# A change to a kernel

A Trainium2 kernel in Tile. Each change is traced through the code before it is run; then its result is given, and at the end why.

## The inputs

From the reference program:

~~~python
D_MODEL = 1024
BATCH = 1
SEQ = 512
DEPTH = 1
N_MEM = 256
RMS_EPS = 1e-6
GN_EPS = 1e-5
ATT_HEADS = 8
ATT_HEAD_DIM = 64
ATT_WIDTH = ATT_HEADS * ATT_HEAD_DIM
ROT_DIM = ATT_HEAD_DIM // 4
ROPE_THETA = 500000.0
DILATED_PATTERNS = ((128, 1), (512, 4), (2048, 16))
RET_HEADS = 4
RET_HEAD_DIM = 128
RET_WIDTH = RET_HEADS * RET_HEAD_DIM
RET_CHUNK = 128
RET_ROPE_THETA = 10000.0
MIX_WIDTH = ATT_WIDTH + RET_WIDTH
IN_PROJ_WIDTH = 3 * ATT_WIDTH + 4 * RET_WIDTH
XATT_HEADS = 4
XATT_HEAD_DIM = D_MODEL // XATT_HEADS
FFN_HIDDEN = -(-(8 * D_MODEL) // (3 * 256)) * 256
DEPTH_2 = 2
HEAD_DIM = 64
LRU_WIDTH = D_MODEL // 2
LRU_BLOCKS = LRU_WIDTH // HEAD_DIM
SB_HEADS = D_MODEL // 256
FOX_HEADS = D_MODEL // 256
SB_WIDTH = SB_HEADS * HEAD_DIM
FOX_WIDTH = FOX_HEADS * HEAD_DIM
D_MIX = LRU_WIDTH + SB_WIDTH + FOX_WIDTH
CONV_WIDTH = 4
LRU_C = 8.0
D_FF = 2816
Q_BLOCK = 128
N_SUB = 3
EPS = 1e-6
N_IN = sum(SPLIT_SIZES)
_drawn_inputs = setup_inputs
def setup_inputs(seed=0):
    out = dict(first_inputs(seed))
    for name, value in second_inputs(seed + 1).items():
        if name != "x":
            out[name + "_2"] = value
    return out
def setup_inputs(seed=0):
    import zlib
    import numpy as np
    out = dict(_drawn_inputs(seed))
    spreads = {}
    factors = {'b_ada_2': 2.966,
     'b_fgate_2': 47.184,
     'conv_b_2': 5.288,
     'b_rgate_2': 63.413,
     'b_igate_2': 24.999,
     'g_qk_2': 5.613}
    for name, (base, spread) in spreads.items():
        noise = np.random.default_rng([zlib.crc32(name.encode()), seed]).standard_normal(out[name].shape)
        drawn = base * np.exp(spread * noise) if base else spread * noise
        out[name] = __import__('jax').numpy.asarray(drawn.astype(out[name].dtype))
    for name, factor in factors.items():
        out[name] = (out[name] * factor).astype(out[name].dtype)
    return out
~~~

## The kernel

This version passes the check below. Parts that the changes do not touch are left out, as marked.

~~~python
import math
from contextlib import ExitStack
import numpy as np
import concourse.bass as bass
import concourse.tile as tile
from concourse import mybir
F32 = mybir.dt.float32
F32R = mybir.dt.float32r
BF = mybir.dt.bfloat16
I32 = mybir.dt.int32
AF = mybir.ActivationFunctionType
OP = mybir.AluOpType
# ... lines 13 to 36 left out
def _pack_down(w):
    parts = []
    for k0, n in SLABS:
        ws = w[k0 * 128:(k0 + n) * 128]
        if n == 9:
            parts.append(_pack_t(ws[8 * 128:]).transpose(1, 0, 2).reshape(1, 128, 1024))
            parts.append(_pack_t(ws[:8 * 128]))
        else:
            parts.append(_pack_4(ws))
    return np.concatenate(parts, 0)
def _rope_table(rot, theta):
    inv = np.float32(theta) ** (-(np.arange(0, rot, 2, dtype=np.float32) / np.float32(rot)))
# ... lines 49 to 78 left out
def _pack(i):
# ... lines 80 to 97 left out
    wi, wv, wf, bd, wo = [], [], [], [], []
    for l in range(2):
        w = f["w_in_2"][l]
        wi.append(_pack_t(w[:, :1536]))
        vv = np.concatenate([w[:, 1536:1792], w[:, 2304:2560], w[:, 1792:2304]], 1)
        wv.append(_pack_tok(vv))
        wf.append(_pack_t(np.pad(w[:, 2560:2564], ((0, 0), (0, 124))))[0])
        b = np.zeros((128, 2, 4, 128), np.float32)
        for q, nm in enumerate(("w_rgate_2", "w_igate_2")):
# ... lines 107 to 109 left out
        bd.append(b.reshape(128, 1024))
        w = f["w_out_2"][l]
        wo.append(np.stack([_pack_4(w[:512]), _pack_4(w[512:])]))
    a["m_t"], a["m_v"], a["m_f"] = np.stack(wi), np.stack(wv), np.stack(wf)
    a["m_bd"], a["m_o"] = np.stack(bd), np.stack(wo)
    vec = np.zeros((128, NV), np.float32)
    def put(name, v):
        o, n = VEC[name]
        vec[:, o:o + n] = v
    for k in ("pre_mix_g", "post_mix_g", "pre_mem_g", "post_mem_g", "mem_norm_g", "pre_ffn_g",
              "post_ffn_g", "attn_gn_g", "ret_gn_g"):
        put(k, _cols(f[k][0]))
    for l in range(2):
        put(f"b_ada{l}", _cols(f["b_ada_2"][l]))
        put(f"g_norm{l}", _cols(f["g_norm_2"][l]))
        put(f"conv_w{l}", _cols(f["conv_w_2"][l]))
        put(f"conv_b{l}", _cols(f["conv_b_2"][l]))
        put(f"b_r{l}", _cols(f["b_rgate_2"][l]))
        put(f"b_i{l}", _cols(f["b_igate_2"][l]))
        put(f"lam{l}", _cols(f["lru_lambda_2"][l]))
        for q, nm in enumerate(("g_q", "g_k")):
            put(f"{nm}{l}", np.concatenate([f["g_qk_2"][l, q]] * 2)[:, None])
        put(f"g_mix{l}", _cols(f["g_mix_out_2"][l]))
        put(f"b_f{l}", np.broadcast_to(f["b_fgate_2"][l], (128, 4)))
    a["vec"] = vec
    a["t_dil"], a["t_dec"], a["t_ra"], a["t_rr"] = _tables()
    return {k: np.ascontiguousarray(v) for k, v in a.items()}
def _dve(n):
    return 0.3 + n / 960.0
def _act(n):
    return 0.4 + n / 1400.0
def _pe(n, passes=4):
    return passes * max(n, 64) / 2400.0
T = dict(early0=4, early1=4, fox_tail=1.09, fox=1.0, plain0=2.6, post0=2.25, plain1=4.41,
# ... lines 144 to 150 stand in the diff
    def __init__(self, us):
        self.us = us
class Stream:
    def __init__(self, gen, ready):
        self.gen, self.ready, self.done = gen, ready, False
class Flow:
    def __init__(self):
        self.t, self.streams = 0.0, []
    def spawn(self, gen, delay=0.0):
        s = Stream(gen, self.t + delay)
        self.streams.append(s)
        return s
    def _step(self, force=False):
        for s in self.streams:
            if s.ready <= self.t:
                break
        else:
            if not force or not self.streams:
                return False
            s = min(self.streams, key=lambda q: q.ready)
            self.t = s.ready
        try:
            r = next(s.gen)
        except StopIteration:
            s.done = True
            self.streams.remove(s)
            return True
        if isinstance(r, Wait):
            s.ready = self.t + r.us
        elif isinstance(r, Stream):
# ... lines 181 to 185 left out
    def run(self, main):
        for r in main:
            if isinstance(r, Stream):
                while not r.done:
                    self._step(True)
            elif isinstance(r, Wait):
                end = self.t + r.us
                while self.t < end and self._step():
# ... lines 194 to 197 left out
            while self._step():
                pass
        while self.streams:
            self._step(True)
def _joined(streams):
    for s in streams:
        while s is not None and not s.done:
# ... lines 205 to 209 left out
class Core:
    def __init__(self, ctx, tc, I, out):
        self.tc, self.nc, self.I, self.out = tc, tc.nc, I, out
        self.cp = ctx.enter_context(tc.tile_pool(name="const", bufs=1))
        self.wp = ctx.enter_context(tc.tile_pool(name="weights", bufs=1))
        self.ap = ctx.enter_context(tc.tile_pool(name="acts", bufs=1))
        self.tp = ctx.enter_context(tc.tile_pool(name="small", bufs=1))
        self.pp = ctx.enter_context(tc.tile_pool(name="psum", bufs=1, space=PSUM))
        self.n = 0
        self.flow = Flow()
# ... lines 220 to 223 left out
    def act(self, name, dt=F32):
        return self.ap.tile([128, S], dt, tag="a", bufs=43, name=self.nm(name))
    def rot(self, name, dt=F32):
        return self.ap.tile([128, S], dt, tag="r", bufs=12, name=self.nm(name))
# ... lines 228 to 233 left out
    def ps(self, tag, name):
        return self.pp.tile([128, S], F32, tag=tag, bufs={"mm": 3, "x": 5}[tag], name=self.nm(name))
# ... lines 236 to 241 left out
    def weights(self, src, e=None):
# ... lines 243 to 247 left out
        raw = self.wp.tile([128, 1024], F32, tag="raw", bufs=3, name=self.nm("wr"))
        nc.sync.dma_start(raw, src)
        hi = self.wp.tile([128, 1024], F32R, tag="hi", bufs=6, name=self.nm("wh"))
        nc.scalar.activation(hi, raw, AF.Copy)
        lo = self.wp.tile([128, 1024], F32R, tag="lo", bufs=6, name=self.nm("wl"))
        (e or nc.vector).tensor_tensor(lo, raw, hi.bitcast(F32), op=OP.subtract)
        return hi, lo
    def mm3(self, ps, ah, al, bh, bl, start, stop):
        mm = self.nc.tensor.matmul
        mm(ps, ah, bh, start=start, stop=False)
        mm(ps, ah, bl, start=False, stop=False)
        mm(ps, al, bh, start=False, stop=stop)
        return _pe(ps.shape[-1], 3)
    def dense_t(self, srcs, X, evac, ahead=0):
        def one(ps, w, sl, ks=range(NK)):
            for k in ks:
                c = slice(k * 128, k * 128 + 128)
                yield self.mm3(ps[:, sl], w[0][:, c], w[1][:, c], X[k][0][:, sl], X[k][1][:, sl],
                               k == 0, k == NK - 1)
        ws, pss = [], []
        for i in range(ahead):
            ws.append(self.weights(srcs[i]))
            pss.append(self.ps("mm" if i < 3 else "x", "mm"))
        for hf in range(2 if ahead else 0):
            yield from _joined([X.made[hf]])
            sl, early = slice(hf * 256, hf * 256 + 256), (T["early0"], T["early1"])[hf]
            for k in range(early):
                for i in range(ahead):
                    yield from one(pss[i], ws[i], sl, (k,))
            for i in range(ahead):
                yield from one(pss[i], ws[i], sl, range(early, NK))
# ... lines 279 to 287 left out
    def dense_tok(self, srcs, X, evac, nt=4, xs=None, e=None):
        first = isinstance(srcs[0], tuple)
        ws = [src if isinstance(src, tuple) else self.weights(src, e) for src in srcs]
        waiting = []
        for t0 in range(0, nt, 2):
# ... lines 293 to 295 left out
            for k in range(NK):
                w = ws[k // 2]
                cs = slice(k % 2 * 512, k % 2 * 512 + 512)
                for i in range(2):
                    sl = slice((t0 + i) * 128, (t0 + i) * 128 + 128)
                    xh, xl = xs(k, sl) if xs else (X[k][0][:, sl], X[k][1][:, sl])
                    yield self.mm3(pss[i], xh, xl, w[0][:, cs], w[1][:, cs], k == 0, k == NK - 1)
            waiting += [(t0, pss)]
            while waiting and not (first and t0 == 0):
# ... lines 305 to 309 left out
    def slab4(self, srcs, X, evac, halves=None, e=None, made=None):
        ws = []
        def mul(ps, m, sl, ks=range(4)):
            w = ws[m // 2]
            for k in ks:
                c = slice((m % 2) * 512 + k * 128, (m % 2) * 512 + k * 128 + 128)
                yield self.mm3(ps, w[0][:, c], w[1][:, c], X[k][0][:, sl], X[k][1][:, sl], k == 0,
                               k == 3)
        if halves is None:
            for m in range(NK):
                if m % 2 == 0:
                    ws.append(self.weights(srcs[m // 2], e))
                ps = self.ps("mm", "sl")
# ... lines 323 to 327 left out
        for hf in range(2):
            if made:
                yield from made(hf)
            sl, pss = slice(hf * 256, hf * 256 + 256), {}
            for m in range(NK):
                pss[m] = self.ps("x" if m % 2 else "mm", "slh")[:, :256]
                late = 3 if hf == 0 and m < 3 else 4
                yield from mul(pss[m], m, sl, range(late))
                if m < 2 and late < 4:
                    continue
                for i in sorted(pss):
                    yield from mul(pss[i], i, sl, range(late, 4))
                    evac(i, pss.pop(i), hf * 256, 256)
            halves(hf)
    def rsqrt(self, src, n, scale, eps):
        nc = self.nc
        m, y = (self.tiny(q, n) for q in ("rs_m", "rs_y"))
        nc.vector.tensor_scalar(m, src, scale, eps, op0=OP.mult, op1=OP.add)
        nc.gpsimd.tensor_tensor(y, m, self.power[:, :n], op=OP.pow)
        return y
    def cols(self, accs, ncol, scale, out):
        ms = self.ps("x", "ms")
        for j in range(ncol):
            for i, acc in enumerate(accs):
# ... lines 352 to 354 left out
        out.append(self.rsqrt(ms[:, :ncol], ncol, scale, RMS_EPS))
    def spread(self, accs, ncol, scale, out):
        y = []
        yield from self.cols(accs, ncol, scale, y)
        yield Wait(T["rsqrt"])
        bc = self.ps("x", "bc")
        for j in range(ncol):
            self.nc.tensor.matmul(bc[:, j * 128:j * 128 + 128],
                                  y[0][:, j:j + 1].to_broadcast([128, 128]), self.ident, start=True,
                                  stop=True)
        out.append(bc[:, :ncol * 128])
        yield 0.22 * ncol
    def square_sum(self, accs, src, mk, add=True):
        nc = self.nc
        sq = mk("sq")
        sq = sq[:, :src.shape[-1]]
        nc.scalar.activation(sq, src, AF.Square)
        if add and accs:
            acc = mk("acc")[:, :src.shape[-1]]
            nc.gpsimd.tensor_tensor(acc, accs.pop(), sq, op=OP.add)
            sq = acc
        accs.append(sq)
    def new_h(self):
        return [(self.act("hh", F32R), self.act("hl", F32R)) for _ in range(NK)]
    def split_scaled(self, src, g, hi, lo):
        self.nc.scalar.activation(hi, src, AF.Copy, scale=g)
        self.nc.vector.scalar_tensor_tensor(lo, src, g, hi.bitcast(F32), op0=OP.mult,
                                            op1=OP.subtract)
    def gain_half(self, hf, m, g, H):
        sl = slice(hf * 256, hf * 256 + 256)
        self.split_scaled(self.X[m][:, sl], g(m), H[m][0][:, sl], H[m][1][:, sl])
    def norm_half(self, hf, bc, g, shift, H):
        nc = self.nc
        sl = slice(hf * 256, hf * 256 + 256)
        for m in range(NK):
            yield Wait(T["norm"])
            t = self.half("hn")
            nc.vector.scalar_tensor_tensor(t, self.X[m][:, sl], g(m), bc, op0=OP.mult, op1=OP.mult)
            hi, lo = H[m][0][:, sl], H[m][1][:, sl]
# ... lines 394 to 397 left out
            else:
                if m % 2:
                    nc.scalar.activation(t, t, AF.Identity, bias=shift(m))
                    nc.scalar.activation(hi, t, AF.Copy)
                    e.tensor_tensor(lo, t, hi.bitcast(F32), op=OP.subtract)
                else:
                    nc.scalar.activation(hi, t, AF.Identity, bias=shift(m))
                    e.scalar_tensor_tensor(lo, t, shift(m), hi.bitcast(F32), op0=OP.add,
                                           op1=OP.subtract)
    def end_plain(self, srcs, X, gate, nxt, H, made=None):
        nc = self.nc
        sums = []
        def evac(m, ps, o, n):
            x = self.X[m][:, o:o + n]
            nc.vector.scalar_tensor_tensor(x, ps, gate(m), x, op0=OP.mult, op1=OP.add)
            if nxt:
                self.square_sum(sums, x, self.half, m)
            else:
                nc.sync.dma_start(self.out[o // 256, m], x)
        def norm(hf, accs):
            bc = []
            yield from self.spread(accs, 2, 1.0 / D, bc)
            yield from self.norm_half(hf, bc[0], nxt[0], nxt[1], H)
        def half(hf):
            if nxt:
                H.made[hf] = self.flow.spawn(norm(hf, list(sums)), T[f"plain{hf}"])
                sums.clear()
        if nxt:
            H += self.new_h()
        yield from self.slab4(srcs, X, evac, half, made=made)
    def end_post(self, srcs, X, Y, gpost, nxt, H, apart=None, made=None):
        nc = self.nc
        sums = []
        def evac(m, ps, o, n):
            y = Y[m][:, o:o + n]
            nc.vector.tensor_tensor(y, ps, y, op=OP.add)
            self.square_sum(sums, y, self.half, o == 0 or m % 4)
        def norm(hf, accs):
            sl = slice(hf * 256, hf * 256 + 256)
            bc, sums2 = [], []
            yield from self.spread(accs, 2, 1.0 / D, bc)
            for m in range(NK):
                yield Wait(T["post"])
                x, y = self.X[m][:, sl], Y[m][:, sl]
                nc.vector.scalar_tensor_tensor(y, y, self.vec(gpost, m), bc[0], op0=OP.mult,
                                               op1=OP.mult)
                (nc.gpsimd if m % 2 else nc.vector).tensor_tensor(x, x, y, op=OP.add)
                if apart:
                    self.gain_half(hf, m, nxt[0], H)
                else:
                    self.square_sum(sums2, x, self.rot, m % 4)
            if apart:
                for m in range(NK):
                    self.square_sum(sums2, self.X[m][:, sl], self.half)
                H.scaled[hf] = self.flow.spawn(apart(hf, sums2), T["apart"])
            else:
                yield Wait(T["squares"])
                bc = []
                yield from self.spread(sums2, 2, 1.0 / D, bc)
                yield from self.norm_half(hf, bc[0], nxt[0], nxt[1], H)
        def half(hf):
            H.made[hf] = self.flow.spawn(norm(hf, list(sums)), T[f"post{hf}"])
            sums.clear()
        H += self.new_h()
        yield from self.slab4(srcs, X, evac, half, made=made)
# ... lines 463 to 467 left out
    def rows_wide(self, hf, accs):
# ... lines 469 to 471 left out
        yield from self.spread(accs, 2, 1.0 / D, bc)
        self.nc.scalar.copy(self.wide[:, hf * 256:hf * 256 + 256], bc[0])
    def ffn(self, gu, dn, H, acc_evac, end):
        nc = self.nc
        hid, gate = {}, {}
        def evac(j0):
            def f(i, ps):
                j = j0 + i // 2
                if i % 2 == 0 and H.scaled[0]:
                    t = gate[j] = self.rot("sg")
# ... lines 482 to 484 left out
                elif i % 2 == 0:
                    gate[j] = self.rot("sg")
# ... lines 487 to 496 left out
        for s, (k0, n) in enumerate(SLABS):
# ... lines 498 to 513 left out
    def y_evac(self, Y):
        def f(s, m, ps):
# ... lines 516 to 518 left out
            else:
                self.nc.vector.tensor_tensor(Y[m], ps, Y[m], op=OP.add)
        return f
    def x_evac(self, gate):
        def f(s, m, ps):
            self.nc.vector.scalar_tensor_tensor(self.X[m], ps, gate(m), self.X[m], op0=OP.mult,
                                                op1=OP.add)
# ... lines 526 to 531 left out
    def flip(self, blocks):
        ps = self.ps("x", "tp")
        for j, b in enumerate(blocks):
            self.nc.tensor.transpose(ps[:, j * 128:j * 128 + 128], b, self.ident)
        return ps[:, :len(blocks) * 128]
    def turn(self, src, name, out, done=None):
        for p in range(4):
# ... lines 539 to 544 left out
            out.append(o)
            yield 0.24
        src.clear()
    def setup(self):
        nc, I = self.nc, self.I
# ... lines 550 to 568 left out
        self.G = self.cp.tile([128, 48], F32, name="G")
# ... lines 570 to 595 left out
    def first_norm(self, g, H, first):
        H += self.new_h()
        def rows(hf):
            sums = []
            for m in range(NK):
                self.square_sum(sums, self.X[m][:, hf * 256:hf * 256 + 256], self.half, m % 4)
            yield Wait(4.0)
            yield from self.rows_apart(hf, sums)
# ... lines 604 to 610 left out
        for q in range(4):
            self.load_x(0, q)
            if q % 2 == 0:
                ws.append(self.weights(first[q // 2]))
        for m in range(NK):
            self.gain_half(0, m, g, H)
        H.scaled[0] = self.flow.spawn(rows(0), T["first0"])
        H.made[1] = self.flow.spawn(made())
        H.scaled[1] = self.flow.spawn(rows(1), T["first1"])
        return ws
    def ada(self):
        nc, I = self.nc, self.I
# ... lines 623 to 625 left out
        for l in range(2):
            ml, g = self.mod[:, l * 72:l * 72 + 72], self.vec(f"g_norm{l}", 0, 24)
            for j in range(3):
                for i in range(j * 24, j * 24 + 24):
                    w = self.wp.tile([128, 1024], F32, tag="raw", bufs=3, name=self.nm("ada"))
                    self.tc.keep_in_program_order(nc.sync.dma_start(w, I["w_ada"][l, i]))
                    nc.vector.tensor_tensor_reduce(out=w, in0=w, in1=c, scale=1.0, scalar=0.0,
                                                   op0=OP.mult, op1=OP.add,
                                                   accum_out=ml[:, i:i + 1])
# ... lines 635 to 637 left out
                nc.vector.tensor_tensor(mj, mj, self.vec(f"b_ada{l}", c0, 24), op=OP.add)
                nc.vector.scalar_tensor_tensor(self.G[:, o:o + 8], mj[:, 8:16], 1.0,
                                               g[:, j * 8:j * 8 + 8], op0=OP.add, op1=OP.mult)
                nc.vector.tensor_scalar(self.gate[:, o:o + 8], mj[:, 16:24], 1.0,
                                        1.0 if j == 1 else 0.5, op0=OP.add, op1=OP.mult)
    def modulated(self, n):
        while next(self.beside, 6) < n:
            pass
    def nxt2(self, l, j):
        return (lambda m: self.G[:, l * 24 + j * 8 + m:l * 24 + j * 8 + m + 1],
# ... lines 648 to 656 left out
    def mixer1(self, H, H2, first):
        nc, I, rs1, flow = self.nc, self.I, self.rs1, self.flow
# ... lines 659 to 661 left out
        def keep(dst, name, func=AF.Copy):
            def f(t, ps):
                dst[t] = self.act(name)
                nc.scalar.activation(dst[t], ps, func, scale=rs1[t])
            return f
        rr = [self.const(I["t_rr"][i], "rr") for i in range(2)]
        def rope_r(dst):
            def f(t, ps):
                a, b, q0 = self.act("rq"), self.rot("rb"), self.rot("rq0")
                nc.scalar.activation(q0, ps, AF.Copy, scale=rs1[t])
# ... lines 672 to 676 left out
                nc.gpsimd.tensor_tensor(a, a, b, op=OP.add)
# ... lines 678 to 681 left out
        flow.spawn(self.turn(q, "rqT", rqT), T["rope"])
        yield from group(4, rope_r(k))
        turned = flow.spawn(self.turn(k, "rkT", rkT), T["rope_k"])
# ... lines 685 to 690 left out
        def retain(hf):
            n0 = hf * 256
            rt = [self.rot("rt") for _ in range(2)]
            for hp in range(2):
                O = self.ps("x", "RO")
                for hh in range(2):
                    h = 2 * hp + hh
                    P_ = {}
                    for m in range(2 * hf + 2):
# ... lines 700 to 708 left out
                        yield _pe(w)
                    yield Wait(T["ret_e"])
                    for nt in range(2):
                        nn = n0 + nt * 128
                        last = 2 * hf + nt
                        oc = slice(hh * 256 + nt * 128, hh * 256 + nt * 128 + 128)
                        for m in range(last + 1):
                            e, a = P_[m]
                            nc.tensor.matmul(O[:, oc], e[:, nn - a:nn - a + 128],
                                             rv[m][:, h * 128:h * 128 + 128], start=m == 0,
                                             stop=m == last)
                        yield _pe(128) * (last + 1)
# ... lines 721 to 729 left out
                for hh in range(2):
                    h = 2 * hp + hh
                    for nt in range(2):
# ... lines 733 to 735 left out
                        nc.scalar.activation(z, O[:, i * 128:i * 128 + 128], AF.Identity,
                                             scale=rs[:, i:i + 1], bias=nb[:, i:i + 1])
                        nc.gpsimd.tensor_tensor(z, z, rg[2 * hf + nt][:, c], op=OP.mult)
            yield Wait(T["ret_gn"])
# ... lines 740 to 748 left out
        kept = flow.spawn(retention(), T["ret"])
# ... lines 750 to 752 left out
        def rope_a(dst):
            def f(t, ps):
                q = self.act("aq")
                nc.scalar.activation(q, ps, AF.Copy, scale=rs1[t])
# ... lines 757 to 765 left out
                nc.vector.tensor_tensor(v, a, b, op=OP.add)
# ... lines 767 to 770 left out
        flow.spawn(self.turn(q, "aqT", qT), T["aq"])
        yield from group(1, rope_a(k))
        turned = flow.spawn(self.turn(k, "akT", kT), T["ak"])
# ... lines 774 to 781 left out
        def turn_half(hf, tiles):
            yield from _joined(tiles)
            yield Wait(T["dil_turn"])
            sl = slice(hf * 256, hf * 256 + 256)
            for p in range(4):
                ps = self.flip([toks[2 * hf + i][:, p * 128:p * 128 + 128] for i in range(2)])
                self.split_scaled(ps, self.vec("attn_gn_g", p), AT[p][0][:, sl], AT[p][1][:, sl])
                yield 0.12
        opened = {}
        tiles = self.heads([lambda t=t: self.dilated(t, qT, kT, v, dil, toks, opened)
                            for t in range(4)], T["dil"], opened)
        for hf in range(2):
            halves.append(flow.spawn(turn_half(hf, tiles[2 * hf:2 * hf + 2]), 1.0))
# ... lines 795 to 800 left out
    def heads(self, makers, delay, opened=None, top=None):
        out = []
        def chain(i):
            if i and opened is None:
                yield from _joined([out[i - 1]])
            elif i:
                yield from _joined(out[:i - 1])
                at = i - 1 if top is None else top - (i - 1)
                while at not in opened or opened[at] > self.flow.t:
                    yield Wait(0.5)
            yield from makers[i]()
        for i in range(len(makers)):
            out.append(self.flow.spawn(chain(i), delay))
        return out
    def dilated(self, t, qT, kT, v, dil, toks, opened):
# ... lines 816 to 820 left out
        def score(h):
# ... lines 822 to 825 left out
            e = es[h] = self.rot("e")
            nc.vector.tensor_tensor_reduce(out=e[:, :n], in0=sc[:, :n], in1=dil[:, (3 - t) * 128:],
                                           scale=-0.125, scalar=3.0e38, op0=OP.add, op1=OP.min,
                                           accum_out=nb[:, h:h + 1])
            nc.scalar.activation(e[:, :n], e[:, :n], AF.Exp, scale=-1.0, bias=nb[:, h:h + 1],
                                 accum_out=l[:, h:h + 1])
            return _pe(n)
        def turn(h):
            e = es.pop(h)
            pt = self.flip([e[:, j * 128:j * 128 + 128] for j in range(t + 1)])
            pts[h] = self.rot("pT")
# ... lines 837 to 844 left out
        yield from self.pipeline(8, score, turn, weigh, _dve(n) + _act(n) + T["dil_1"],
                                 _act(n) + T["dil_2"],
                                 lambda: opened.update({t: self.flow.t}))
        yield Wait(T["dil_tail"])
        sq = self.rot("osq")
        nc.scalar.activation(sq, O, AF.Square)
        ss, l2 = self.tiny("ss", 8), self.tiny("l2", 8)
        nc.vector.tensor_reduce(ss, sq.rearrange("p (h d) -> p h d", d=64), axis=AX.X, op=OP.add)
        nc.vector.scalar_tensor_tensor(l2, l, 64.0 * RMS_EPS, l, op0=OP.mult, op1=OP.mult)
        nc.vector.tensor_tensor(ss, ss, l2, op=OP.add)
        rs = self.rsqrt(ss, 8, 1.0 / 64, 0.0)
        yield Wait(T["dil_end"])
        a = toks[t] = self.rot("a")
# ... lines 858 to 860 left out
    def pipeline(self, n, first, second, third, lat1, lat2, opened=lambda: None):
        flow = self.flow
        r2, r3 = {}, {}
        i = [0, 0, 0]
        while i[2] < n:
            if i[2] < i[1] and r3[i[2]] <= flow.t:
                yield third(i[2])
                i[2] += 1
            elif i[1] < i[0] and i[1] - i[2] < 2 and r2[i[1]] <= flow.t:
                c = second(i[1])
                r3[i[1]] = flow.t + c + lat2
                i[1] += 1
                yield c
            elif i[0] < n and i[0] - i[1] < 2:
                c = first(i[0])
                r2[i[0]] = flow.t + c + lat1
                i[0] += 1
                if i[0] == n:
                    opened()
                yield c
            else:
                nxt = [r3[i[2]]] if i[2] < i[1] else []
                if i[1] < i[0] and i[1] - i[2] < 2:
                    nxt.append(r2[i[1]])
                yield Wait(max(min(nxt) - flow.t, 0.01))
    def mem_rows(self):
        nc, I = self.nc, self.I
        xm, sums = [], []
        for i in range(4):
            x = self.rot("mx")
            nc.sync.dma_start(x, I["mem"][:, i * 512:i * 512 + 512])
            xm.append(x)
            for j in range(2):
                self.square_sum(sums, x[:, j * 256:j * 256 + 256], self.half)
        self.M = []
        def rows():
            out = []
            yield from self.spread(sums, 2, 1.0 / D, out)
            for i in range(4):
                hi, lo = self.act("mh", F32R), self.act("ml", F32R)
                for j in range(2):
                    m, sl = 2 * i + j, slice(j * 256, j * 256 + 256)
                    t = self.half("mn")
                    nc.vector.scalar_tensor_tensor(t, xm[i][:, sl], self.vec("mem_norm_g", m),
                                                   out[0], op0=OP.mult, op1=OP.mult)
                    nc.scalar.activation(hi[:, sl], t, AF.Copy)
                    nc.vector.tensor_tensor(lo[:, sl], t, hi[:, sl].bitcast(F32), op=OP.subtract)
                    self.M.append((hi[:, sl], lo[:, sl]))
        self.mem_made = self.flow.spawn(rows(), T["mem"])
    def mem_kv(self):
        nc, I, M = self.nc, self.I, self.M
        yield self.mem_made
        self.K = []
        for i in range(8):
# ... lines 915 to 922 left out
            self.K.append(kt[:, i % 2 * 256:i % 2 * 256 + 256])
            nc.scalar.activation(self.K[i], ps[:, :256], AF.Copy)
        self.Vm = {}
        for g in range(2):
# ... lines 927 to 930 left out
            yield from self.dense_tok([I["w_v"][4 * g + c] for c in range(4)], None, keep, nt=2,
                                      xs=lambda k, sl: (M[k][0][:, sl], M[k][1][:, sl]))
    def cross(self, H, H2):
        nc, I, rs1, flow = self.nc, self.I, self.rs1, self.flow
# ... lines 935 to 944 left out
        def head(h):
            ex = []
            for tp in range(2):
                sc = self.ps("x", "CS")
                for tt in range(2):
# ... lines 950 to 954 left out
                    yield 2 * _pe(256)
# ... lines 956 to 958 left out
                e = self.rot("ce")
                for tt in range(2):
                    sl, r = slice(tt * 256, tt * 256 + 256), rs16[2 * tp + tt]
                    b = mx[:, tt:tt + 1]
                    nc.vector.scalar_tensor_tensor(b, b, -1.0, r, op0=OP.mult, op1=OP.mult)
                    nc.scalar.activation(e[:, sl], sc[:, sl], AF.Exp, scale=r, bias=b,
                                         accum_out=l[:, tt:tt + 1])
                nc.vector.reciprocal(l, l)
                for tt in range(2):
                    sl = slice(tt * 256, tt * 256 + 256)
                    nc.vector.tensor_scalar(e[:, sl], e[:, sl], l[:, tt:tt + 1], None, op0=OP.mult)
                ex.append(e)
            yield Wait(T["mem_e"])
            pT = []
            for j in range(2):
                ps = self.flip([ex[t // 2][:, t % 2 * 256 + j * 128:t % 2 * 256 + j * 128 + 128]
                                for t in range(4)])
                o = self.rot("cp")
                self.copy(j, o, ps)
                pT.append(o)
                yield 0.24
            yield Wait(T["mem_p"])
            for f in range(2):
# ... lines 982 to 991 left out
                yield 2 * _pe(512)
        W = I["w_q"]
        done = []
        yield from self.dense_t([W[i] for i in range(4)], H, keep(0), 4)
        for h in range(4):
            if h > 1:
                yield from self.dense_t([W[2 * h + i] for i in (0, 1)], H, keep(2 * h))
            done.append(flow.spawn(head(h), T["mem_q"]))
# ... lines 1000 to 1005 left out
    def log1p(self, e, n):
        nc = self.nc
        s, s2, p = self.tiny("lp_s", n), self.tiny("lp_q", n), self.tiny("lp_p", n)
        nc.vector.tensor_scalar(s, e, 2.0, None, op0=OP.add)
# ... lines 1010 to 1012 left out
        nc.vector.tensor_scalar(p, s2, 2.0 / 17, 2.0 / 15, op0=OP.mult, op1=OP.add)
        for d in (13, 11, 9, 7, 5, 3, 1):
            nc.vector.tensor_tensor(p, p, s2, op=OP.mult)
            nc.vector.tensor_scalar(p, p, 2.0 / d, None, op0=OP.add)
        nc.vector.tensor_tensor(p, p, s, op=OP.mult)
        return p
    def neg_log_sigmoid(self, y, n):
        nc = self.nc
        e, r = self.tiny("ls_e", n), self.tiny("ls_r", n)
        nc.scalar.activation(e, y, AF.Abs)
        nc.scalar.activation(e, e, AF.Exp, scale=-1.0)
        p = self.log1p(e, n)
        nc.vector.tensor_scalar(r, y, -1.0, 0.0, op0=OP.mult, op1=OP.max)
        nc.vector.tensor_tensor(r, r, p, op=OP.add)
        return r
    def load_table(self, number):
        nc = self.nc
        return self.tc.keep_in_program_order(nc.scalar.add_instruction(mybir.InstLoadActFuncSet(
            act_func_set_id=number, name=nc.get_next_instruction_name(),
            engine=mybir.EngineType.Activation, ins=[], outs=[])))
    def lru_consts(self):
        nc = self.nc
        self.a4, self.hb = [], []
        for l in range(2):
            sp = self.neg_log_sigmoid(self.vec(f"lam{l}", 0, 4), 4)
            a4, hb = (self.cp.tile([128, 8], F32, name=f"{q}{l}") for q in ("a4", "hb"))
            nc.vector.tensor_scalar(a4[:, :4], sp, 4.0, None, op0=OP.mult)
            nc.vector.tensor_scalar(a4[:, 4:], sp, -4.0, None, op0=OP.mult)
            for q, b in enumerate(("b_r", "b_i")):
                nc.vector.tensor_scalar(hb[:, q * 4:q * 4 + 4], self.vec(f"{b}{l}", 0, 4), 0.5, None,
                                        op0=OP.mult)
# ... lines 1044 to 1050 stand in the diff
            nc.sync.dma_start(bd[q], I["m_bd"][l][:, q * 512:q * 512 + 512])
        a4, hb = self.a4[l], self.hb[l]
        U, R, G = [], [], []
        for m in range(4):
            while len(LX) <= m:
# ... lines 1056 to 1097 stand in the diff
                                               op0=OP.mult, op1=OP.mult)
                hi, lo = HL[m][0][:, sl], HL[m][1][:, sl]
                nc.scalar.activation(hi, t, AF.Copy)
                nc.vector.tensor_tensor(lo, t, hi.bitcast(F32), op=OP.subtract)
        yield Wait(T["lru_sum"])
        yield from norm(0)
        opened["half"] = flow.t
        yield from norm(1)
    def mixer2(self, l, H, H2):
        nc, I, flow = self.nc, self.I, self.flow
        Q, K, v = {}, {}, {}
        fT = self.rot("fT")
        def entry(i, ps):
            if i == 4:
                nc.scalar.activation(fT[:4], ps[:4], AF.Copy)
                return
            d = self.act("sqk")
            if i < 2:
                nc.scalar.activation(d, ps, AF.Copy, scale=0.125)
                Q[i] = d
            else:
                nc.vector.tensor_copy(d, ps)
                K[i - 2] = d
        yield from self.dense_t([I["m_t"][l, 8 + i] for i in range(4)] + [I["m_f"][l]], H, entry, 5)
        self.calm = False
        self.table = self.load_table(6)
        fqk, FT, squares = {}, [], {}
        def qk(t, ps):
            o, sq = self.act("fqk"), self.rot("fsq")
            fqk[t] = o
            nc.scalar.activation(o, ps, AF.Copy)
            nc.scalar.activation(sq, o, AF.Square)
            if t % 2 == 0:
                squares[t] = self.tiny("fss", 16)
            ss = squares[t - t % 2]
            nc.vector.tensor_reduce(ss[:, t % 2 * 8:t % 2 * 8 + 8],
                                    sq.rearrange("p (h d) -> p h d", d=64), axis=AX.X, op=OP.add)
            if t % 2:
                rs = self.rsqrt(ss, 16, 1.0 / 64, RMS_EPS)
                for i in range(2):
                    oh = fqk[t - 1 + i].rearrange("p (h d) -> p h d", d=64)
# ... lines 1139 to 1142 left out
        def scaled(p, o, ps):
            if p < 2:
                nc.scalar.activation(o, ps, AF.Copy, scale=g8)
# ... lines 1146 to 1148 left out
        def gates():
# ... lines 1150 to 1154 left out
            nc.vector.tensor_tensor(fy.rearrange("p (t h) -> p t h", t=4),
                                    fp[:, :16].rearrange("p (t h) -> p t h", t=4),
                                    self.vec(f"b_f{l}", 0, 4)[:, None, :].to_broadcast([128, 4, 4]),
                                    op=OP.add)
            nlf = self.neg_log_sigmoid(fy, 16)
            yield 0.2
            yield Wait(T["gate_f"])
# ... lines 1162 to 1168 left out
            yield Wait(T["gate_s"])
            for h in range(4):
# ... lines 1171 to 1175 left out
                o = self.act("fb")
                nc.scalar.activation(o, ps, AF.Copy)
                FB.append(o)
                yield 4 * _pe(128)
        gated = flow.spawn(gates(), 4.0)
        YT = {}
        def new_y(*ks):
            YT.update((k, (self.act("yh", F32R), self.act("yl", F32R))) for k in ks)
        def scores(q, k, p, t, mask):
            n = t * 128 + 128
            rows, scs = [slice(0, 64), slice(64, 128)], [self.ps("x", "S2") for _ in range(2)]
            for r, sc in zip(rows, scs):
                nc.tensor.matmul(sc[:, :n], q[p][r, t * 128:n], k[p][r, :n], start=True, stop=False)
            for u in range(2):
                for r, sc in zip(rows, scs):
                    nc.tensor.matmul(sc[:, n - 128:n], self.identb[r, u], mask[r, u], start=False,
                                     stop=u == 1)
            return [sc[:, :n] for sc in scs]
        def turn(e, h, t):
            n = t * 128 + 128
            pt = self.flip([e[:, j * 128:j * 128 + 128] for j in range(t + 1)])
            pT = self.rot("pT2")
            self.copy(h, pT[:, :n], pt)
            return pT
        def weigh(pT, h, t, O, v0):
            for j in range(t + 1):
                nc.tensor.matmul(O[:, h * 64:h * 64 + 64], pT[:, j * 128:j * 128 + 128],
                                 v[j][:, v0 + h * 64:v0 + h * 64 + 64], start=j == 0, stop=j == t)
# ... lines 1204 to 1215 stand in the diff
            for p in range(2):
                self.split_scaled(ps[:, p * 128:p * 128 + 128], self.vec(f"g_mix{l}", 4 + y0 + p),
                                  YT[y0 + p][0][:, sl], YT[y0 + p][1][:, sl])
            yield 0.12
        ends = {}
        def fox(t):
            n = t * 128 + 128
            yield from _joined([turned, gated])
            while len(v) <= t:
                yield Wait(0.5)
            m, b, lsum = self.tiny("fm", 4), self.tiny("fb", 4), self.tiny("fl", 4)
            O = self.ps("x", "FO")
            nf = NF[:, t * 4:t * 4 + 4]
            es, pts, scs = {}, {}, {}
            def score(h):
                if h % 2 == 0:
                    scs[h], scs[h + 1] = scores(FT[:2], FT[2:], h // 2, t, self.mask["le"])
                sc = scs.pop(h)
                e = es[h] = self.rot("fe")
                nc.vector.tensor_tensor_reduce(out=e[:, :n], in0=sc, in1=FB[h][:, :n], scale=1.0,
                                               scalar=-3.0e38, op0=OP.add, op1=OP.max,
                                               accum_out=m[:, h:h + 1])
                c = slice(h, h + 1)
                nc.vector.tensor_tensor(b[:, c], nf[:, c], m[:, c], op=OP.subtract)
                nc.vector.tensor_tensor(b[:, c], b[:, c], nf[:, c], op=OP.subtract)
                nc.scalar.activation(e[:, :n], e[:, :n], AF.Exp, bias=b[:, c],
                                     accum_out=lsum[:, c])
                return 0.0 if h % 2 else _pe(n) + 0.2
            def second(h):
                pts[h] = turn(es.pop(h), h, t)
                return 0.06 * (t + 1)
            yield from self.pipeline(4, score, second, lambda h: weigh(pts.pop(h), h, t, O, 256),
                                     _dve(n) + _act(n) + T["fox_1"], _act(n) + T["fox_2"])
            yield Wait(T["fox_tail"])
            rl = self.tiny("frl", 4)
            nc.vector.reciprocal(rl, lsum)
            o = self.half("fo")
            nc.vector.tensor_tensor(o.rearrange("p (h d) -> p h d", d=64),
                                    O[:, :256].rearrange("p (h d) -> p h d", d=64),
                                    rl[:, :, None].to_broadcast([128, 4, 64]), op=OP.mult)
            ends[2, t] = flow.spawn(finish(o, t, 2))
        def stick(t):
            n = t * 128 + 128
            Z, L = [], []
            while self.table is None:
                yield Wait(0.5)
            for h in range(4):
                if h % 2 == 0:
                    scs = scores(Q, K, h // 2, t, self.mask["lt"])
                sc = scs[h % 2]
                z = self.rot("z")
                z, a = (z[:, :n], z[:, 256:256 + n]) if t < 2 else (z[:, :n], self.rot("ab")[:, :n])
                nc.vector.tensor_copy(z, sc)
                with self.tc.issue_after(self.table.ins):
                    nc.scalar.activation(a, sc, AF.Abs)
                    nc.scalar.activation(a, a, AF.Exp, scale=-1.0)
                Z.append(z), L.append(a)
                if h % 2:
                    yield _pe(n) + 0.2
            one = self.ones1.to_broadcast([128, n])
            for h in range(4):
                nc.scalar.activation(L[h], L[h], AF.Ln, bias=1.0)
                nc.vector.scalar_tensor_tensor(L[h], Z[h], 0.0, L[h], op0=OP.max, op1=OP.add)
                nc.vector.tensor_tensor_scan(L[h][:, ::-1], one, L[h][:, ::-1], 0.0,
                                             op0=OP.mult, op1=OP.add)
# ... lines 1281 to 1286 stand in the diff
            while len(v) <= t:
                yield Wait(0.5)
            O = self.ps("x", "SO")
            pts = {}
            def second(h):
                pts[h] = turn(Z[h], h, t)
                return 0.06 * (t + 1)
            yield from self.pipeline(4, lambda h: 0.0, second, lambda h: weigh(pts.pop(h), h, t, O, 0),
                                     0.0, _act(n) + T["stick_2"])
            Z.clear()
            ends[0, t] = flow.spawn(finish(O[:, :256], t, 0))
        opened = {}
        new_y(0, 1)
        sticks = self.heads([lambda t=t: stick(t) for t in (3, 2, 1, 0)], T["stick"], opened, 3)
        def keep(t, ps):
            v[t] = self.act("v2")
            self.copy(t, v[t], ps)
        yield from self.dense_tok([I["m_v"][l, c] for c in range(4)], H, keep, e=nc.gpsimd)
        yield from self.dense_tok([I["m_v"][l, 4 + c] for c in range(4)], H, qk)
        turned = flow.spawn(self.turn(fqk, "fT", FT, scaled), T["fqk"])
        new_y(2, 3)
        foxes = self.heads([lambda t=t: fox(t) for t in (3, 2, 1, 0)], T["fox"])
        LX, LG, HL = {}, {}, []
        cw = lambda j, m: self.vec(f"conv_w{l}", j * 4 + m)
        def lru_in(i, ps):
            if i < 4:
                u = self.act("lx")
                nc.vector.tensor_scalar(u, ps, cw(3, i), self.vec(f"conv_b{l}", i), op0=OP.mult,
                                        op1=OP.add)
                for d in (1, 2, 3):
                    nc.vector.scalar_tensor_tensor(u[:, d:], ps[:, :S - d], cw(3 - d, i), u[:, d:],
                                                   op0=OP.mult, op1=OP.add)
                LX[i] = u
            else:
                LG[i - 4] = self.act("lgg")
                self.copy(i, LG[i - 4], ps)
        lru = flow.spawn(self.lru(l, LX, LG, HL, opened), 1.0)
        yield from self.dense_t([I["m_t"][l, i] for i in range(8)], H, lru_in)
        H.clear()
        gate = self.gate2(l, 1)
        def ev(m, ps, o, n):
            nc.vector.scalar_tensor_tensor(self.X[m], ps, gate(m), self.X[m], op0=OP.mult, op1=OP.add)
        yield from _joined(sticks + foxes)
        yield from _joined(list(ends.values()))
        yield from self.slab4(I["m_o"][l, 1], [YT[k] for k in range(4)], ev, e=nc.gpsimd)
        YT.clear()
        def made(hf):
            if hf == 0:
                while "half" not in opened:
                    yield Wait(0.5)
            else:
                yield from _joined([lru])
        self.modulated(3 * l + 3)
        yield from self.end_plain(I["m_o"][l, 0], HL, gate, self.nxt2(l, 2), H2, made)
    def program(self, stop):
        I = self.I
        self.setup()
        H, Hn = Rows(), Rows()
        ws = self.first_norm(self.nxt1("pre_mix_g")[0], H, [I["w_in"][12 + c] for c in range(2)])
        yield from self.mixer1(H, Hn, ws)
        self.beside = self.ada()
        H, Hn = Hn, Rows()
        if stop == 1:
            return
        yield from self.cross(H, Hn)
        H, Hn = Hn, Rows()
        if stop == 2:
            return
        Y = {}
# ... lines 1356 to 1382 left out
    def run(self, stop=99):
        with self.tc.manual_schedule(engines={mybir.EngineType.PE}):
            self.flow.run(self.program(stop))
# ... lines 1386 to 1390 left out
def _launch(arrays, stop=99):
    import concourse.bacc as bacc
    nc = bacc.Bacc("TRN2", target_bir_lowering=False, num_devices=1)
    I, feed = {}, {}
    for k, v in arrays.items():
        feed[f"in_{k}_dram"] = v
        I[k] = nc.dram_tensor(f"in_{k}_dram", v.shape, mybir.dt.from_np(v.dtype),
# ... lines 1398 to 1409 left out
~~~

## The check

Each version is built for the chip and then run in the instruction-level simulator with its race detector on. The run must end, and the outputs must be finite and agree with the reference within bounds. A version can fail by a data race, a semaphore race, a deadlock, NaN or inf, wrong values, a read of memory that it has not written, or a refusal by the build. The simulator fills memory that was never written with NaN and refuses most reads of bytes that still belong to an earlier tile. Tile gives a tile its slot at its first write; tiles of one tag take their slots in the order in which the code first writes them, while other ready work may be reordered; a deadlock over slots is found when the kernel is built.

## Change 1, to the kernel above

~~~diff
--- before.py
+++ after.py
@@ -144,7 +144,7 @@
          post1=4.2, dil_tail=1.5, dil_end=5.0, dil_turn=2.3, rsqrt=3.51, norm=0.6, post=0.38,
          apart=8.0, squares=4.73, rope=10.0, rope_k=6.24, ret=4.0, ret_e=2.0, ret_gn=8.0, aq=4.0,
          ak=4.0, dil=2.0, mem=8.0, dil_1=0.11, dil_2=0.5, mem_e=6.32, mem_p=2.24, mem_q=1.5,
-         lru_tanh=2.88, lru_sum=25.0, lru_end=2.52, fqk=8.0, gate_f=24.0, gate_s=0.6, finish=4.91,
+         lru_tanh=2.88, lru_sum=16.0, lru_end=2.52, fqk=8.0, gate_f=24.0, gate_s=0.6, finish=4.91,
          fox_1=0.9, fox_2=0.41, stick_2=0.8, stick_h=2.0, stick_o=0.0, stick_l=4.0, stick_m=1.0,
          stick=12.0, first0=10.5, first1=15.9)
 class Wait:
@@ -1044,7 +1044,7 @@
             self.a4.append(a4), self.hb.append(hb)
     def lru(self, l, LX, LG, HL, opened):
         nc, I, flow = self.nc, self.I, self.flow
-        while "last" not in opened:
+        while "table" not in opened:
             yield Wait(0.3)
         bd = [self.act("bd") for _ in range(2)]
         for q in range(2):
@@ -1056,42 +1056,42 @@
                 yield Wait(0.5)
             u = LX[m]
             r, g = self.act("lr"), self.act("li")
-            for q, o in enumerate((r, g)):
-                ps = self.ps("x", "lg")
-                nc.tensor.matmul(ps, bd[q][:, m * 128:m * 128 + 128], u,
-                                 start=True, stop=True)
-                nc.scalar.activation(o, ps, AF.Tanh, scale=0.5,
-                                     bias=hb[:, q * 4 + m:q * 4 + m + 1])
-                yield _pe(512)
-                yield Wait(0.3)
-            nc.vector.scalar_tensor_tensor(u, g, 1.0, u, op0=OP.add, op1=OP.mult)
-            nc.scalar.activation(g, r, AF.Tanh, scale=a4[:, m:m + 1], bias=a4[:, m:m + 1])
+            with self.tc.issue_after(opened["table"]):
+                for q, o in enumerate((r, g)):
+                    ps = self.ps("x", "lg")
+                    nc.tensor.matmul(ps, bd[q][:, m * 128:m * 128 + 128], u,
+                                     start=True, stop=True)
+                    nc.scalar.activation(o, ps, AF.Tanh, scale=0.5,
+                                         bias=hb[:, q * 4 + m:q * 4 + m + 1])
+                nc.vector.scalar_tensor_tensor(u, g, 1.0, u, op0=OP.add, op1=OP.mult)
+                nc.scalar.activation(g, r, AF.Tanh, scale=a4[:, m:m + 1], bias=a4[:, m:m + 1])
+                c = a4[:, 4 + m:5 + m]
+                last = nc.scalar.activation(r, r, AF.Exp, scale=c, bias=c)
+            q = self.rot("a2")
+            nc.gpsimd.tensor_tensor(q, r, r, op=OP.mult)
+            nc.vector.scalar_tensor_tensor(g, q, 1.0, g, op0=OP.add, op1=OP.mult)
             U.append(u), R.append(r), G.append(g)
+            yield 2 * _pe(512)
+            yield Wait(2.0)
         bd.clear()
-        for m in range(4):
-            c = a4[:, 4 + m:5 + m]
-            nc.scalar.activation(R[m], R[m], AF.Exp, scale=c, bias=c)
+        while "last" not in opened or len(LG) < 4:
+            yield Wait(0.3)
         for m in range(4):
             u, a, g = U[m], R[m], G[m]
-            q = self.rot("a2")
-            nc.gpsimd.tensor_tensor(q, a, a, op=OP.mult)
-            nc.vector.scalar_tensor_tensor(g, q, 1.0, g, op0=OP.add, op1=OP.mult)
-        for m in range(4):
-            u, a, g = U[m], R[m], G[m]
-            nc.scalar.activation(g, g, AF.Sqrt, scale=0.25)
+            with self.tc.issue_after(opened["last"]):
+                root = nc.scalar.activation(g, g, AF.Sqrt, scale=0.25)
             nc.gpsimd.tensor_tensor(u, u, g, op=OP.mult)
             nc.vector.tensor_tensor_scan(g, a, u, 0.0, op0=OP.mult, op1=OP.add)
-        while len(LG) < 4:
-            yield Wait(0.5)
         sums = []
         for m in range(4):
-            nc.scalar.activation(LG[m], LG[m], AF.Gelu_apprx_tanh)
+            with self.tc.issue_after(root.ins):
+                nc.scalar.activation(LG[m], LG[m], AF.Gelu_apprx_tanh)
             nc.vector.tensor_tensor(U[m], G[m], LG[m], op=OP.mult)
-            self.square_sum(sums, U[m], self.rot)
+            self.square_sum(sums, U[m], self.rot, m < 3)
         HL += [(self.act("lh", F32R), self.act("ll", F32R)) for _ in range(4)]
         def norm(hf):
             sl, out = slice(hf * 256, hf * 256 + 256), []
-            yield from self.spread([sums[0][:, sl]], 2, 1.0 / 512, out)
+            yield from self.spread([sq[:, sl] for sq in sums], 2, 1.0 / 512, out)
             for m in range(4):
                 t = self.half("ln")
                 nc.vector.scalar_tensor_tensor(t, U[m][:, sl], self.vec(f"g_mix{l}", m), out[0],
@@ -1204,12 +1204,12 @@
             return 0.22 * (t + 1)
         def finish(o, t, y0):
             sq, ss = self.half("fsq"), self.tiny("fs", 1)
-            nc.scalar.activation(sq, o, AF.Square, accum_out=ss)
+            squared = nc.scalar.activation(sq, o, AF.Square, accum_out=ss)
             rs = self.rsqrt(ss, 1, 1.0 / 256, RMS_EPS)
             y = self.half("fy")
             nc.vector.tensor_scalar(y, o, rs, None, op0=OP.mult)
             if (t, y0) == (0, 2):
-                opened["last"] = True
+                opened["last"] = squared.ins
             yield Wait(T["finish"])
             ps = self.flip([y[:, p * 128:p * 128 + 128] for p in range(2)])
             sl = slice(t * 128, t * 128 + 128)
@@ -1281,6 +1281,8 @@
                 nc.gpsimd.tensor_tensor(Z[h], Z[h], L[h], op=OP.subtract)
                 nc.scalar.activation(Z[h], Z[h], AF.Exp)
                 yield Wait(T["stick_h"] * _dve(n))
+            if t == 0:
+                opened["table"] = self.load_table(0).ins
             L.clear()
             opened[t] = self.flow.t + T["stick_o"] * _dve(n)
             yield Wait(T["stick_l"] + T["stick_m"] * _dve(n))
~~~

### Trace

1. Hunks in order.
 - `T`: `lru_sum` 25.0 to 16.0, a planning delay in the trace clock.
 - `lru` start: waits for key `"table"` instead of `"last"`; this moves the first writes of `bd` (tag `a`, 43 slots).
 - Gate loop: two `lg` PSUM tiles (tag `x`, 5 slots) per m with no yield between; Tanh, Tanh, Exp under `issue_after`; `a2` (tag `r`, 12 slots) moves into the loop, as does the `g` product.
 - After the loop: a wait for `"last"` and four `LG`; Sqrt under `opened["last"]`, Gelu under `root.ins`; `sums` gets two entries; `norm` spreads over both.
 - `finish`: keeps `squared` and stores its `.ins`.
 - `stick`: at t == 0, `load_table(0)` is traced and its `.ins` stored under `"table"`.

2. `lru_sum`. Is data guarded by this number? `Wait` only sets `s.ready` in the trace; Tile derives the dependencies from accesses. It moves the place of the `norm` matmuls in the PE order and nothing else, and 16.0 leaves them behind their producers in code order. Closed.

3. Keys and values. `heads` looks up integer keys and compares `opened[at] > self.flow.t`; `"table"`, `"last"` and `"half"` are strings, so they do not collide. `"last" not in opened` only tests presence. Each `mixer2` makes its own `opened = {}`, so layer 1 does not see layer 0's instructions. `stick(0)` always reaches its store, since it does not depend on `lru`. Closed.

4. Gate arithmetic, m = 0. r = tanh of half the gate; `u = (g + 1) * u`; g = tanh(a4*r + a4); then r = exp(c*r + c) overwrites r after g has read it. `q = r*r`, `g = (q + 1) * g`. The removed code performed these same operations on the same bytes, only in separate loops; the new loop keeps the read of r by the second Tanh ahead of the in-place Exp. `c = a4[:, 4 + m:5 + m]` covers columns 4 to 7 of an 8-column tile. The GpSimd operands are SBUF tiles. Values close.

5. Sums. m = 0 appends sq0; m = 1 and m = 2 pop and add; m = 3 has `add=False` and appends sq3. `sums` holds (sq0+sq1+sq2) and sq3. `cols` loops `for i, acc in enumerate(accs)`; its inner matmul flags are left out, but `end_post` also gives it two accumulators (`m % 4` over 8 tiles). The slices `sq[:, sl]` are 256 wide and `ncol` is 2. Closed.

6. Ordering edges. Can `issue_after` form a cycle alone? Each named instruction is traced before the block, and the edges go from later instructions back to it on the ACT engine. Sqrt waits for the Square of fox(0); that Square depends on nothing from `lru` by data. Closed as to direct edges; slots remain.

7. PSUM `x`. Long-lived tiles are `FO` and, near the end of a stick, `SO`; `S2`, `tp` and `lg` are released by DVE or ACT reads. The two `lg` tiles of a trip need Tanh, whose outputs `r` and `g` need `a` slots. So PSUM is safe only while tag `a` can supply slots.

8. Tag `a`, facts. Which tiles still have readers while fox runs? H: 8 pairs, 16, read by every `lru_in` group until i = 7. `v2`: 4, read by `weigh` until fox(0). `fb`: 4, read by every fox. FT: 4; the allocation in `turn` is left out. YT: `new_y` makes two pairs at a time, 8 tiles in all, first written by the finishes of the sticks and of fox(3), and last read by the later `slab4`. That is 32 without FT, 36 if FT uses `act`. `sqk` is released after the sticks' scores.

9. What did the old order add? LX up to 4, then LG. The old `lru` body began only after `"last"`, stored once every weigh matmul of fox(0) had been traced. At that point the 8 tiles `v2` and `fb` (and FT) have no later reader, so `bd` and the eight `lr`/`li` tiles reuse their slots. With 36 plus 4 LX, the count is 40 within 43. The removed wait was therefore also a slot guard.

10. What does the new order add? `"table"` is stored in `stick(0)`. Trace clock from the spawn of the sticks: stick starts at 12; stick(3) opens near 21, stick(2) near 28, stick(1) near 38, stick(0) near 43. Main at that time: two `dense_tok` calls of 32 steps × 0.64 = 20.5 each, plus the sticks' PE time, so `lru` is spawned near 50 with `"table"` already present.
 Fox waits for `turned`, spawned with `T["fqk"]` = 8, so it begins near 59. Fox(3) by `pipeline`: scores 1.05 twice, lat1 about 2.5 twice, turns, lat2 about 1.2, weighs, tail 1.09: about 12. The four foxes are chained by `_joined([out[i - 1]])` and take 30 to 40. Fox(0) ends at roughly 90 to 100.

11. LX by hand. One group of `dense_t` is 8 × 0.64 = 5.1 of PE time, slowed by the fox streams. LX0 appears near 55, LX1 near 63, LX2 near 79 and LX3 in the 80s. `lru` needs only LX[m], so trips m = 0, 1 and 2 are traced while fox(1) or fox(0) still has matmuls to come. After trip 2 the first writes are `bd` 2, LX 3, `lr`/`li` 6: 11.
 With fox(3) finished near 75 (YT complete): 36 + 11 = 47 against 43. With trip 3 and LX3: 50. If FT were elsewhere: 32 + 11 = 43, then 46 with LX3, `lr`, `li`.

12. Does the excess merely wait? U, R and G are read again only after `"last"`, so `lr`, `li` and `lx` cannot be released early; H needs i = 7; YT needs `slab4`. Only the FT, `fb` and `v2` releases would help, and those need fox(0)'s PE instructions. PE runs in the traced order (`manual_schedule`). Once about `li` of trip 1 is the 44th tile, LX2 cannot be written, since first writes of one tag follow code order. Trip 2's `nc.tensor.matmul(ps, bd[q]..., u, ...)` reads LX2 and stands in PE order ahead of fox(0)'s last matmuls. Fox(0) cannot run behind it, so nothing frees a slot.

13. Could three `mm` tiles let PE run on until H is released? They let later `lru_in` groups proceed past one blocked evacuation, but not past the blocked `lru` matmul in the same queue. That path does not help. The clock figures are estimates: a much faster fox would free 12 slots in time, as would live tiles fewer than counted.

14. Remaining places. The ACT load in `stick(0)` follows its own Exp in program order; stick(1)'s Ln was traced before it. Whether another load is inserted is not printed. The `r` slots gain one extra live `sq`; `a2` is released without PE. No fault there.

15. Weighing. Arithmetic, keys and edges close. The removed `"last"` wait kept ten `a` tiles out of the fox window; the new start raises the count to about 47 to 50 of 43 while the releases sit behind blocked PE work. The forecast is a slot deadlock found at build, subject to the estimated clock and the unseen `turn` line.

Verdict before the run: it deadlocks (chance of passing: 33 in 100).

### Result

The version deadlocked.

~~~text
DeadlockException: Deadlock detected!
Tile wh_2415_12229 (needed by I-12230, InstActivation from kernel.py::251) is waiting for a slot of tag 'hi' of pool 'weights' (bufs=6); all of that tag's slots are held by wh_2293_11753, wh_2331_11895, wh_2368_12019, wh_2385_12082, wh_2391_12122, wh_2396_12155.
Tile ada_2440_12366 (needed by I-12367, InstDMACopy from kernel.py::631) is waiting for a slot of tag 'raw' of pool 'weights' (bufs=3); all of that tag's slots are held by wr_2414_12227, wr_2419_12261, wr_2424_12295.
Tile lx_2291_11746 (needed by I-11747, InstTensorScalarPtr from kernel.py::1316) is waiting for a slot of tag 'a' of pool 'acts' (bufs=43); all of that tag's slots are held by bd_2207_11406, bd_2208_11407, fT_2229_11483, fT_2231_11490, fT_2233_11497, fT_2235_11504, fb_2115_10993, fb_2117_11000, fb_2119_11007, fb_2121_11014, hh_1914_9929, hh_1916_9931, hh_1918_9933, hh_1920_9935, hh_1922_9937, hh_1924_9939, hh_1926_9941, hh_1928_9943, hl_1915_9930, hl_1917_9932, hl_1919_9934, hl_1921_9936, hl_1923_9938, hl_1925_9940, hl_1927_9942, hl_1929_9944, li_2224_11465, li_2263_11630, lr_2223_11464, lr_22 [cut]
If the tiles on a line above must be live at the same time, raise bufs= for their tag or give some of them another tag.
  line 1408, in kernel: nc, feed = _launch(_pack(inputs))
  line 1402, in _launch: with tile.TileContext(nc) as tc:
~~~

## Trying a fix

Step 12 found this: lx_2291 cannot get one of the 43 slots of tag 'a', with all 16 hh and hl tiles and two bd tiles held. The start on "table" set it off. The printed holder list is cut; the 'hi' and 'raw' waits are likely consequences of the stopped matmuls.

~~~diff
--- before.py
+++ after.py
@@ -1045,5 +1045,5 @@
     def lru(self, l, LX, LG, HL, opened):
         nc, I, flow = self.nc, self.I, self.flow
-        while "table" not in opened:
+        while "table" not in opened or len(LG) < 4:
             yield Wait(0.3)
         bd = [self.act("bd") for _ in range(2)]
~~~

Once LG has four entries, every matmul reading H stands earlier in PE order, so its 16 slots free without lru or fox(0). Even with all v2, the later set is FT 4, fb 4, v2 4, YT 8, LX 4, LG 4, bd 2, lr and li 8: 38 of 43. Before that, H, FT, fb, v2, YT, LX and three LG make 43. Remaining risks are the x and r slots beside fox and activation ordering. Chance of passing: 82 in 100.

The patched version passed the check.

The patched version passed, so the run bears out that holding `lru` back until `LG` has four entries removes the slot deadlock; it was not run on a chip. The patch cures the fault. It gives up the gate trips beside the `lru_in` groups but keeps the fused loop, the early table load and the ordering edges. That all H matmuls precede the fourth `LG` rests partly on left-out lines of `dense_t`. Overlap with fox was not shown. The try's "without lru or fox(0)" holds for `lru` only: PE keeps its written order, so any fox(0) matmuls written ahead of the last `lru_in` matmuls must run before `H` is released. By the trace's own estimates, `LX3` comes in the 80s and four more groups of at least 5.1 follow, so the fourth `LG` may come after fox(0) ends at 90 to 100; the patched wait may then start `lru` no earlier than the old one did. The try's 43 is an upper count: `YT` is complete only after fox(3), when `v[3]` has no reader, so at most 42 of those tiles are live together.

## Why change 1 failed

A slot of a tag is given at the tile's first write, and first writes of one tag follow code order; the check states both. Under `manual_schedule` the PE also keeps its written order, so a tile's release must not stand behind a matmul that waits for its slot. Before the change, `while "last" not in opened` protected these lines: it is set in `finish` of fox(0), after every fox matmul is written. The patched wait uses the release of H instead of the releases of fox.

On a chip. The build stops while the instructions are being ordered, so no program exists and nothing reaches a chip.

The trace in hindsight. Steps 8 to 12 decided it: early `lru` tiles in tag `a`, with releases behind blocked PE work.

- Steps 1 and 4 miscount the Tanh instructions: each trip has three, two on the gate PSUM tiles and one that reads `r`, so the one that must precede the in-place Exp is the third and not "the second Tanh". The code keeps that order.
- Step 2, "nothing else", is false: `Wait(T["lru_sum"])` also moves where the ACT and DVE code and the tile writes of `norm` are placed.
- Step 8, "read by `weigh` until fox(0)", does not hold for all four `v2`: `weigh` reads only `j <= t`, so `v[3]` ends with fox(3). After fox(3) the base is 35.
- Step 11, "36 + 11 = 47" and "50", should be 46 and 49; its "43" and "46" without FT should be 42 and 45, and step 15's "47 to 50" should be 46 to 49. Step 9's "40" should likewise be 39, and it leaves out the `LG` tiles that the step names.
- Step 12, "those need fox(0)'s PE instructions", is false for `v[2]` and `v[1]`, which end with fox(2) and fox(1). "`li` of trip 1 is the 44th tile" is wrong too: `li_2263` holds a slot, and `lx_2291` is the one refused.

The `fT` names settle that FT uses tag `a`. Steps 10 and 11 rested on estimated times, and the FT count on a left-out line. The trace named the fox releases; the patched version passes by waiting for the release of H.

To carry over. When a change lets a stream start earlier, count the live tiles of each tag it writes at that moment, and check whether the releases it needs stand behind its own matmuls in a manually ordered PE queue. A removed wait may have been the guard on slots.
